# A change to a kernel

A Trainium2 kernel in raw Bass. Each change is traced through the code before it is run; then its result is given, and at the end why.

## The inputs

From the reference program:

~~~python
D_MODEL = 1024
BATCH = 1
SEQ = 512
DEPTH = 2
N_A = DEPTH // 2
N_B = DEPTH - N_A
POOL_WINDOWS = (2, 4, 8, 16)
N_POOL_GROUPS = len(POOL_WINDOWS)
GROUP_CH = D_MODEL // N_POOL_GROUPS
HEAD_DIM = 64
N_Q_HEADS = D_MODEL // HEAD_DIM
N_KV_HEADS = 4
Q_PER_KV = N_Q_HEADS // N_KV_HEADS
WINDOW = 128
BLOCK = 128
ROPE_THETA = 10000.0
ATTN_SCALE = 1.0 / math.sqrt(HEAD_DIM)
NEG_INF = -1e30
D_FF = 2816
CONV_WIDTH = 3
RMS_EPS = 1e-6
N_MIXERS = 2
N_A_LAYERS = (DEPTH + 1) // 2
N_B_LAYERS = DEPTH // 2
NORM_EPS = 1e-5
D_FF_2 = 4 * D_MODEL
N_MOD = 6
S5_WIDTH = D_MODEL
S5_GROUP = 16
S5_GROUPS = S5_WIDTH // S5_GROUP
S5_STATE = 64
S5_CHUNK = 128
S5_DT_MIN = 0.001
S5_DT_MAX = 0.1
M2_D_INNER = 2 * D_MODEL
M2_HEADDIM = 64
M2_HEADS = M2_D_INNER // M2_HEADDIM
M2_GROUPS = 4
M2_HPG = M2_HEADS // M2_GROUPS
M2_STATE = 128
M2_CONV = 4
M2_CHUNK = 128
M2_CONV_DIM = M2_D_INNER + 2 * M2_GROUPS * M2_STATE
M2_IN_DIM = M2_D_INNER + M2_CONV_DIM + M2_HEADS
M2_DT_MIN = 0.001
def setup_inputs(seed=0):
    out = dict(first_inputs(seed))
    for name, value in second_inputs(seed + 1).items():
        if name != "x":
            out[name + "_2"] = value
    return out
def setup_inputs(seed=0):
    import zlib
    import numpy as np
    out = dict(_drawn_inputs(seed))
    spreads = {}
    factors = {'ffn_conv_b': 3.481,
     'norm_mix_g_2': 5.718,
     'norm_mlp_g_2': 3.869,
     's5_lambda_re_2': 64.0,
     's5_lambda_im_2': 64.0,
     's5_log_dt_2': 64.0,
     's5_b_re_2': 64.0,
     's5_b_im_2': 64.0,
     's5_c_re_2': 64.0,
     's5_c_im_2': 64.0,
     's5_b_glu_2': 8.0,
     'm2_conv_b_2': 43.194,
     'm2_d_2': 52.16,
     'm2_norm_g_2': 25.917}
    for name, (base, spread) in spreads.items():
        noise = np.random.default_rng([zlib.crc32(name.encode()), seed]).standard_normal(out[name].shape)
        drawn = base * np.exp(spread * noise) if base else spread * noise
        out[name] = jnp.asarray(drawn.astype(out[name].dtype))
    for name, factor in factors.items():
        out[name] = (out[name] * factor).astype(out[name].dtype)
    return out
~~~

## The kernel

This version passes the check below. Parts that the changes do not touch are left out, as marked.

~~~python
from contextlib import ExitStack, contextmanager
import numpy as np
import concourse.bass as bass
from concourse import mybir
P = 128
T = 512
D = 1024
DC = D // P
FF = 2816
FC = FF // P
FH = FC // 2
MC = 4 * D // P
MH = MC // 2
DI = 2 * D
ZC = DI // P
XC = (DI + 2 * 4 * P) // P
NH2 = DI // 64
NB = T // P
TILE = 16 * P
HALF = FH * P
EPS_A, EPS_B = 1e-6, 1e-5
# ... lines 22 to 49 left out
for _name, _cols in [
# ... lines 51 to 54 left out
    ("m2_conv_b", XC), ("m2_d", ZC), ("m2_norm", ZC), ("dt_bias", 1), ("a_log", 1), ("sinks", 16),
# ... lines 56 to 69 left out
    def after(self, k=1):
# ... lines 71 to 84 left out
def build(nc, weights, ada, vecs, consts, x_in, pos_in, s5_b, s5_c, out, stop=None):
    f32, f32r, i32 = mybir.dt.float32, mybir.dt.float32r, mybir.dt.int32
    ALU, ACT, AX = mybir.AluOpType, mybir.ActivationFunctionType, mybir.AxisListType
    ADD, SUB, MUL, MAX = ALU.add, ALU.subtract, ALU.mult, ALU.max
# ... lines 89 to 93 left out
    KB = 1024
# ... lines 95 to 97 left out
    a_hi, a_lo = place("a_hi", 16 * T, f32r), place("a_lo", 16 * T, f32r)
# ... lines 99 to 105 left out
    sq, sqsum, rstd = place("sq", 2 * T), place("sqsum", T), place("rstd", T)
# ... lines 107 to 109 left out
    ident, perm, ones = place("ident", P), place("perm", P), place("ones", P)
# ... lines 111 to 139 left out
    zt, xbc = place("zt", ZC * T, offset=A0), place("xbc", XC * T, offset=A0 + 32 * KB)
    xdt, xdtd = place("xdt", NB * T, offset=H0), place("xdtd", NB * T, offset=H0 + 8 * KB)
    prev = place("prev", 3 * T, offset=H0 + 16 * KB)
    b_tok, cbm = place("b_tok", T, offset=H0 + 22 * KB), place("cbm", T, offset=H0 + 24 * KB)
    ea, ytmp = place("ea", 2 * T, offset=H0 + 26 * KB), place("ytmp", T, offset=H0 + 30 * KB)
    yg = place("yg", 4 * T, offset=S0 + 4 * KB)
# ... lines 146 to 154 left out
    ps = nc.psum_tensor("ps", [P, 8 * T], f32).__enter__()
    def bank(b, cols=T, p0=0, p1=P, off=0):
        return ps[p0:p1, b * T + off:b * T + off + cols]
    NORM, MOD = 4, 5
    def v(name, col=0, p=P):
        a, n = VECS[name]
        if isinstance(col, int):
            assert col < n
            return vec[0:p, a + col:a + col + 1]
        return vec[0:p, bass.ds(col + a, 1)]
# ... lines 165 to 167 left out
    def chunk(t, c, n=1):
        return t[:, c * T:(c + n) * T] if isinstance(c, int) else t[:, bass.ds(c * T, n * T)]
# ... lines 170 to 172 left out
    def sem(name):
        if name not in sems:
            sems[name] = nc.semaphore(name).__enter__()
        return sems[name]
# ... lines 177 to 204 left out
    def _(sp):
# ... lines 206 to 215 left out
        for name, tiles, width, _ in phases:
# ... lines 217 to 226 left out
            if name == "pool":
                sp.dma_start(ident[:, :], consts[:, 0:P]).then_inc(sem("ident_landed"), 16)
# ... lines 229 to 240 left out
    def _(pe):
# ... lines 242 to 244 left out
        def products(dst, o, rhs_hi, rhs_lo, start, last):
            nc.tensor.matmul(dst, w_hi[:, o:o + P], rhs_hi, start=start, stop=False)
            nc.tensor.matmul(dst, w_hi[:, o:o + P], rhs_lo, start=False, stop=False)
            return nc.tensor.matmul(dst, w_lo[:, o:o + P], rhs_hi, start=False, stop=last)
# ... lines 249 to 262 left out
        def ada_sum():
            col = C["ada"].now() * 2 + MOD * T
            pe.wait_ge(ada_summed, C["ada"].after())
            for m in range(2):
                last = nc.tensor.matmul(ps[:, bass.ds(col + m, 1)], ada_acc[:, m * P:(m + 1) * P], ones[:, 0:1],
# ... lines 268 to 291 left out
        def norm_sum_matmul():
# ... lines 293 to 296 left out
            nc.tensor.matmul(bank(NORM), ones[:, :], sqsum[:, :], start=True, stop=True).then_inc(norm_sum, 1)
            C["sum"].after()
        def ffn(layer, hb):
            ab = 2 * FH * layer
            phase(f"ffn{layer}_in_a", DC, 2, h_hi, h_lo, h_ready, hb, "in_a")
            phase(f"ffn{layer}_out_a", FH, 1, a_hi, a_lo, a_ready, ab, "out_a")
            phase(f"ffn{layer}_in_b", DC, 2, h_hi, h_lo, h_ready, hb, "in_b")
            phase(f"ffn{layer}_out_b", FH, 1, a_hi, a_lo, a_ready, ab + FH, "out_b")
# ... lines 305 to 315 left out
        for grp in range(4):
# ... lines 317 to 337 left out
        linear_tile("kproj", DC, 2, a_hi, a_lo, h_ready, phase_base)
# ... lines 339 to 341 left out
        for n in range(NB):
            for k in range(DC):
                t0, o = k * T + n * P, u * TILE + k * 256
                nc.tensor.matmul(bank(n, 256), a_hi[:, t0:t0 + P], w_hi[:, o:o + 256], start=(k == 0), stop=False)
                nc.tensor.matmul(bank(n, 256), a_hi[:, t0:t0 + P], w_lo[:, o:o + 256], start=False, stop=False)
                last = nc.tensor.matmul(bank(n, 256), a_lo[:, t0:t0 + P], w_hi[:, o:o + 256],
# ... lines 348 to 355 left out
        def scores(i):
# ... lines 357 to 359 left out
            for hh in range(4):
                h = 4 * gkv + hh
                p0, c0, k0 = 64 * (h % 2), (h // 2) * T + n * P, gkv * (P + T) + n * P
                last = nc.tensor.matmul(bank(hh % 2, 256, off=256 * (hh // 2)), q[p0:p0 + 64, c0:c0 + P],
# ... lines 364 to 367 left out
        for i in range(UNITS):
# ... lines 369 to 373 left out
            for kb_ in range(2):
                for hh in range(4):
                    o = (i % 2) * 1024 + hh * 256 + kb_ * P
                    last = nc.tensor.transpose(bank(2 + kb_, P, off=hh * P), s_sb[:, o:o + P], ident[:, :])
# ... lines 378 to 400 left out
        for half in range(2):
            pe.wait_ge(sem("b_bar_done"), half + 1)
            for j in range(DC):
                last = nc.tensor.transpose(bank(6 + j // 4, P, off=(j % 4) * P),
                                           b_bar[:, half * 1024 + j * P:half * 1024 + (j + 1) * P], ident[:, :])
# ... lines 406 to 410 left out
        S = {"bu": Count(1), "ub": Count(), "h": Count(), "y": Count(2)}
        def inputs5(j):
# ... lines 413 to 415 left out
            for i in range(4):
                rhs = ub[32 * i:32 * i + 32, j * P:(j + 1) * P]
                for half in range(2):
                    last = nc.tensor.matmul(bank(i, P, off=half * P),
# ... lines 420 to 429 left out
                    c0 = part * 1024 + (4 * j + i) * 32
                    last = nc.tensor.matmul(bank(6 + j % 2, P, 32 * i, 32 * i + 32), c_mat[:, c0:c0 + 32],
                                            p5[j % 2][k][:, i * P:(i + 1) * P], start=(k == 0), stop=(k == 3))
            last.then_inc(sem("y5_done"), 1)
        def block5(more):
            for j in range(DC):
                if j < DC - 2 or more:
                    inputs5((j + 2) % DC)
                outputs5(j)
        inputs5(0)
        inputs5(1)
        with rounds(pe, NB - 1, *[(c, DC) for c in S.values()]):
            block5(True)
        block5(False)
        phase("s5_glu", DC, 2, h_hi, h_lo, h_ready, 40)
        norm_sum_matmul()
        if stop == "x5":
            return
        def mlp(layer):
            ab = 4 * FH + 2 * MH * layer
            hb = 48 + 16 * layer
            phase(f"mlp{layer}_in_a", DC, 2, h_hi, h_lo, h_ready, hb)
            phase(f"mlp{layer}_out_a", MH, 1, a_hi, a_lo, a_ready, ab)
            phase(f"mlp{layer}_in_b", DC, 2, h_hi, h_lo, h_ready, hb)
            phase(f"mlp{layer}_out_b", MH, 1, a_hi, a_lo, a_ready, ab + MH)
            norm_sum_matmul()
        mlp(0)
        if stop == "x6":
            return
        for k_ in ("act", "dve"):
            pe.wait_ge(acc_free[k_], freed[k_]["m2_dt"])
        linear_tile("m2_dt", DC, 1, h_hi, h_lo, h_ready, 56)
        pe.wait_ge(sem("dt_copied"), 1)
        phase("m2_z", DC, 2, h_hi, h_lo, h_ready, 56)
        pe.wait_ge(sem("acs_done"), 1)
        for k_, row in enumerate((acs_row, dt_row)):
            for c in range(NB):
                last = nc.tensor.transpose(bank(6, 32, off=k_ * P + c * 32), row[0:32, c * P:(c + 1) * P], ident[0:32, 0:32])
        last.then_inc(sem("rows_t"), 1)
        nc.tensor.matmul(bank(7, P), ones[0:32, :], diag[0:32, :], start=True, stop=True).then_inc(sem("alast_done"), 1)
        phase("m2_xbc", DC, 2, h_hi, h_lo, h_ready, 56)
        pe.wait_ge(sem("acs_split"), 1)
        for k_ in ("act", "dve"):
# ... lines 473 to 497 stand in the diff
            pe.wait_ge(sem("cb_copied"), grp + 1)
            def spread(hh):
                n = 8 * grp + hh
                if hh >= 2:
                    pe.wait_ge(sem("diff_done"), n - 1)
                    pe.wait_ge(sem("ea_done"), n - 1)
                pick = ident_r[0:32, n:n + 1].broadcast_to([32, P])
                nc.tensor.matmul(bank(hh % 2), pick, acs_hi[0:32, :], start=True, stop=False)
                nc.tensor.matmul(bank(hh % 2), pick, acs_lo[0:32, :], start=False, stop=True).then_inc(sem("bc_done"), 1)
            spread(0)
            spread(1)
            for hh in range(8):
                n, pair, q_ = 8 * grp + hh, 4 * grp + hh // 2, hh // 2
                if hh % 2 == 0:
                    if q_ >= 2:
                        pe.wait_ge(sem("y_summed"), pair - 1)
                    for c in range(1, NB):
                        last = nc.tensor.matmul(bank(4 + q_ % 2, P, off=c * P), prev[:, (c - 1) * T + q_ * P:(c - 1) * T + (q_ + 1) * P],
                                                blk(Cf, c), start=True, stop=True)
                    last.then_inc(sem("off_done"), 1)
                if hh < 6:
                    spread(hh + 2)
                pe.wait_ge(sem("m_ready"), n + 1)
                p0 = 64 * (hh % 2)
                for c in range(NB):
                    last = nc.tensor.matmul(bank(2 + q_ % 2, P, p0, p0 + 64, off=c * P),
# ... lines 524 to 534 stand in the diff
            return
        mlp(1)
    @block.scalar
    def _(act):
        g, split = Count(), Count()
        C = {k: Count() for k in ("norm", "sq", "x", "hf", "conv", "prod", "qraw", "land0", "land1")}
        C["free_dve"] = Count(2)
        def split_hi():
            if split.n >= total:
                return
            u = split.n % 2
            act.wait_ge(raw_landed[u], C[f"land{u}"].after(16))
            if split.n >= 2:
                act.wait_ge(tile_done, split.now() + 2)
            nc.scalar.activation(w_hi[:, u * TILE:(u + 1) * TILE], raw[:, u * TILE:(u + 1) * TILE],
                                 ACT.Copy).then_inc(w_hi_done, 1)
            split.after()
        def tiles(name, body, *counts, splits=False):
            def step():
                if not splits:
                    split_hi()
                act.wait_ge(tile_done, tile_at(g.now()))
                body(g.n % 2)
                g.after()
            left = TILES[name]
            n = (left - (2 if split.n + left > total else 0)) // 2
            with rounds(act, n, (g, 2), (split, 2), (C["land0"], 16), (C["land1"], 16),
                        *[(c, 2 * per) for c, per in counts]):
                step()
                step()
            for _ in range(left - 2 * n):
                step()
        def square(src, slot, **scaled):
            act.wait_ge(sq_added, C["sq"].now())
            nc.scalar.activation(chunk(sq, slot), src, ACT.Square, **scaled).then_inc(sq_ready, 1)
            C["sq"].after()
        def norm_start():
            C["sq"].n = 9 * C["norm"].n
        def norm_std(eps, scale=1.0):
            act.wait_ge(norm_sum, C["norm"].after())
            nc.scalar.activation(rstd[:, :], bank(NORM), ACT.Sqrt, bias=eps, scale=scale).then_inc(std_done, 1)
        def x_squares():
            norm_start()
# ... lines 578 to 580 left out
        def split_norm(dst, shift=None):
            for c in range(DC):
                act.wait_ge(hf_done, C["hf"].after())
                b = 0.0 if shift is None else shift(c)
                nc.scalar.activation(chunk(dst, c), chunk(tg, c % 2), ACT.Identity, bias=b).then_inc(h_hi_done, 1)
# ... lines 586 to 594 left out
        for c in range(DC):
            act.wait_ge(sem("pool_df"), c + 1)
            nc.scalar.activation(chunk(dd_hi, c), chunk(f, c), ACT.Copy).then_inc(sem("pool_dhi"), 1)
        norm_start()
        for grp in range(4):
            act.wait_ge(tile_done, grp + 1)
            for m in range(2):
                square(bank(2 * (grp % 2) + m), m, scale=v("pool_scale", 2 * grp + m))
            for m in range(2):
                ins = nc.scalar.activation(chunk(f, 2 * grp + m), bank(2 * (grp % 2) + m), ACT.Identity,
                                           scale=v("pool_scale", 2 * grp + m))
# ... lines 606 to 614 left out
        def ffn(layer):
            wcol, bcol = 3 * 2 * FC * layer, 2 * FC * layer
            hidden = Count()
            def conv_glu(u):
                j = hidden.now()
                for m, t in ((0, tg), (1, tv)):
                    nc.scalar.activation(chunk(t, u), bank(2 * u + m), ACT.Identity,
                                         scale=v("conv_w", j + (wcol + 2 * 2 * FC + m * FC)),
                                         bias=v("conv_b", j + (bcol + m * FC))).then_inc(conv_pre, 1)
# ... lines 624 to 627 left out
                nc.scalar.activation(chunk(a_hi, slot.now()), chunk(gl, u), ACT.Copy).then_inc(a_hi_done, 1)
# ... lines 629 to 631 left out
            def copy_out(u):
                nc.scalar.activation(chunk(f, out_chunk.now()), bank(2 * u), ACT.Copy).then_inc(acc_free["act"], 1)
# ... lines 634 to 651 left out
            norm_std(EPS_A if layer == 0 else EPS_B)
# ... lines 653 to 656 left out
        nc.scalar.activation(cosT[:, :], sinT[:, :], ACT.Sin, scale=0.5).then_inc(sem("half_sin"), 1)
        nc.scalar.activation(chunk(tv, 1), sinT[:, :], ACT.Sin).then_inc(sem("full_sin"), 1)
        split_norm(a_hi)
        split_norm(h_hi)
        rope_done, qraw = sem("rope_done"), sem("qraw")
        def copy_raw(u):
            for m in range(2):
                act.wait_ge(rope_done, C["qraw"].now())
                nc.scalar.activation(chunk(tg, m), bank(2 * u + m), ACT.Copy).then_inc(qraw, 1)
# ... lines 666 to 669 left out
        for m in range(2):
            nc.scalar.activation(chunk(tg, m), bank(2 * (g.n % 2) + m), ACT.Copy).then_inc(qraw, 1)
        for m in range(2):
            act.wait_ge(rope_done, m + 1)
            for half in range(2):
                dst0 = (2 * m + half) * (P + T) + P
                for to in range(2):
                    ins = nc.scalar.activation(kdup[64 * to:64 * to + 64, dst0:dst0 + T],
                                               sq[64 * half:64 * half + 64, m * T:(m + 1) * T], ACT.Copy)
# ... lines 679 to 682 left out
        for n in range(NB):
            ins = nc.scalar.activation(v_tok[:, (n + 1) * 256:(n + 2) * 256], bank(n, 256), ACT.Copy)
# ... lines 685 to 688 left out
        def exps(i):
            b = (i % 2) * 24
            act.wait_ge(sem("nm_ready"), i + 1)
            for hh in range(4):
                o = (i % 2) * 1024 + hh * 256
                nc.scalar.activation(s_sb[:, o:o + 256], s_sb[:, o:o + 256], ACT.Exp,
                                     bias=mx[:, b + 4 + hh:b + 5 + hh], accum_out=mx[:, b + 12 + hh:b + 13 + hh])
            nc.scalar.activation(mx[:, b + 16:b + 20], mx[:, b + 8:b + 12], ACT.Exp).then_inc(sem("exp_done"), 1)
        exps(0)
        for i in range(4 * NB):
# ... lines 699 to 702 left out
            nc.scalar.activation(p_t[:, (i % 2) * 1024:(i % 2) * 1024 + 512], bank(2), ACT.Copy).then_inc(sem("pt_a"), 1)
# ... lines 704 to 706 left out
            nc.scalar.activation(as3(h_hi[:, :], DC)[:, 2 * gkv:2 * gkv + 2, n * P:(n + 1) * P],
                                 as3(bank(6, 256), 2), ACT.Copy).then_inc(sem("o_hi"), 1)
        o_chunk = Count()
        def copy_f(u):
            for m in range(2):
                square(bank(2 * u + m), m)
            for m in range(2):
                ins = nc.scalar.activation(chunk(f, o_chunk.now() + m), bank(2 * u + m), ACT.Copy)
# ... lines 715 to 730 left out
        def copy_u(u):
            for m in range(2):
                ins = nc.scalar.activation(chunk(f, u_chunk.now() + m), bank(2 * u + m), ACT.Copy)
# ... lines 734 to 739 left out
        nc.scalar.activation(sv(7), sv(4), ACT.Tanh, scale=0.5)
        nc.scalar.activation(sv(8), sv(3), ACT.Sin)
        nc.scalar.activation(sv(9), sv(3), ACT.Sin, scale=0.5).then_inc(sem("s5_funcs"), 1)
        tiles("s5_in", copy_u, (u_chunk, 2))
        act.wait_ge(sem("turns_done"), 1)
        nc.scalar.activation(sin5[:, :], turn5[:, :], ACT.Sin, scale=6.283185)
        nc.scalar.activation(cos5[:, :], turn5[:, :], ACT.Sin, scale=3.1415925).then_inc(sem("tables"), 1)
        for half in range(2):
            act.wait_ge(sem("b_t_psum"), half + 1)
            nc.scalar.activation(b_t[:, half * 1024:(half + 1) * 1024], ps[:, 6 * T:8 * T], ACT.Copy).then_inc(sem("b_t_done"), 1)
        S = {"done": Count(), "used": Count(2)}
        act.wait_ge(sem("turns_used"), 1)
        nc.scalar.activation(as3(ub[:, :], DC), as3(f[:, :], DC)[:, :, 0:P], ACT.Copy).then_inc(sem("ub_ready"), DC)
        def block5(b):
            for j in range(DC):
# ... lines 755 to 757 left out
                nc.scalar.activation(as3(bu5[j % 2][:, :], 4), as3(ps[:, 0:4 * T], 4)[:, :, 0:2 * P],
                                     ACT.Copy).then_inc(sem("bu_copied"), 1)
                if b is not None:
                    nc.scalar.activation(ub[:, j * P:(j + 1) * P], f[:, bass.ds(b * P + (j * T + P), P)],
                                         ACT.Copy).then_inc(sem("ub_ready"), 1)
# ... lines 763 to 766 left out
        for c in range(DC):
# ... lines 768 to 771 left out
            nc.scalar.activation(chunk(h_hi, c), chunk(gl, c % 2), ACT.Copy).then_inc(h_hi_done, 1)
        oc, xw = Count(), Count(freed["dve"]["s5_glu"])
        def glu(u):
            j = oc.now()
            nc.scalar.activation(chunk(tg, u), bank(2 * u), ACT.Identity, bias=v("b_glu", j)).then_inc(sem("glu_pre"), 1)
            nc.scalar.activation(chunk(tv, u), bank(2 * u + 1), ACT.Sigmoid, bias=v("b_glu", j + DC)).then_inc(sem("glu_pre"), 1)
# ... lines 778 to 782 left out
        norm_std(EPS_B)
# ... lines 784 to 786 left out
        def mlp(layer):
            ar = Count(4 * FH + 2 * MH * layer)
            rsq = Count(2 * MH * layer)
            def relu(u):
# ... lines 791 to 793 left out
                for t in (tg, tv):
                    act.wait_ge(sem("relu_sq"), rsq.after())
                    nc.scalar.activation(chunk(a_hi, hc.now()), chunk(t, u), ACT.Copy).then_inc(a_hi_done, 1)
# ... lines 797 to 812 left out
                    norm_start()
                    tiles(f"mlp{layer}_out_b", squares, (oc, 1), (xw, 1), (C["sq"], 1))
            norm_std(EPS_B)
        mlp(0)
        split_norm(h_hi, lambda c: mod[:, ADA + c:ADA + c + 1])
        if stop == "x6":
            return
        split_hi()
        act.wait_ge(tile_done, tile_at(g.n))
        act.wait_ge(h_ready, 64)
        nc.scalar.activation(tg[0:32, 0:T], bank(2 * (g.n % 2), T, 0, 32), ACT.Identity, bias=v("dt_bias", 0, 32)).then_inc(sem("dt_copied"), 1)
        nc.scalar.activation(small32, v("a_log", 0, 32), ACT.Exp).then_inc(sem("a_exp"), 1)
        g.after()
        act.wait_ge(sem("dt_abs"), 1)
        nc.scalar.activation(tg[0:32, T:2 * T], gl[0:32, 0:T], ACT.Exp, scale=-1.0).then_inc(sem("dt_exp"), 1)
        act.wait_ge(sem("dt_onep"), 1)
        nc.scalar.activation(tv[0:32, 0:T], tv[0:32, T:2 * T], ACT.Ln).then_inc(sem("dt_ln"), 1)
        zc = Count()
        def silu_z(u):
            nc.scalar.activation(chunk(zt, zc.now()), bank(2 * u), ACT.Silu).then_inc(sem("xbc_done"), 1)
            nc.scalar.activation(chunk(zt, zc.now() + 1), bank(2 * u + 1), ACT.Silu).then_inc(acc_free["act"], 1)
            zc.after(2)
        tiles("m2_z", silu_z, (zc, 2))
        act.wait_ge(sem("acs_done"), 1)
        act.wait_ge(sem("ident_landed"), 16)
        nc.scalar.activation(ident_r[0:32, :], ident[0:32, 0:32], ACT.Copy)
        nc.scalar.activation(acs_hi[0:32, :], acs_row[0:32, :], ACT.Copy).then_inc(sem("acs_hi_done"), 1)
        act.wait_ge(sem("rows_t"), 1)
        nc.scalar.activation(sq[:, 0:256], bank(6, 256), ACT.Copy).then_inc(sem("rows_copied"), 1)
        act.wait_ge(sem("decay_arg"), 1)
        nc.scalar.activation(decay, decay, ACT.Exp)
        nc.scalar.activation(cdec[:, :], bank(7, P), ACT.Exp, scale=float(D)).then_inc(sem("cdec_done"), 1)
        xc, xd, fd, gc = Count(), Count(ZC // 2), Count(freed["dve"]["m2_xbc"]), Count(2 * FH * 2)
        def conv_silu(u):
            act.wait_ge(sem("xbc_done"), xd.now(2))
            for m, t in ((0, tg), (1, tv)):
                nc.scalar.activation(chunk(t, u), bank(2 * u + m), ACT.Identity, scale=v("m2_conv_w", xc.now() + (3 * XC + m)),
                                     bias=v("m2_conv_b", xc.now() + m)).then_inc(conv_pre, 1)
            split_hi()
            act.wait_ge(gate_conv, gc.after())
            nc.scalar.activation(chunk(xbc, xc.now()), chunk(tg, u), ACT.Silu).then_inc(sem("xbc_done"), 1)
            act.wait_ge(acc_free["dve"], fd.after())
            nc.scalar.activation(chunk(xbc, xc.now() + 1), chunk(tv, u), ACT.Silu).then_inc(sem("xbc_done"), 1)
# ... lines 856 to 869 stand in the diff
                act.wait_ge(sem("diff_done"), n + 1)
                nc.scalar.activation(lmat[n % 3], lmat[n % 3], ACT.Exp).then_inc(sem("exp2_done"), 1)
                if q_ >= 2 and hh % 2 == 0:
# ... lines 873 to 878 stand in the diff
                    act.wait_ge(sem("y_summed"), 4 * (grp + 1))
# ... lines 880 to 890 stand in the diff
            square(chunk(x, oc.now()), (u + FIRST["m2_out"]) % 2)
            oc.after()
        norm_start()
        tiles("m2_out", squares, (oc, 1), (xw, 1), (C["sq"], 1))
        norm_std(EPS_B)
        split_norm(h_hi, lambda c: mod[:, ADA + 24 + c:ADA + 25 + c])
        if stop == "x7":
            return
        mlp(1)
    @block.vector
    def _(dve):
        g, split = Count(), Count()
        C = {k: Count() for k in ("norm", "step", "hi", "lo", "conv", "a_hi", "x", "qraw", "ada", "landed")}
        def mark(ins):
            ins.then_inc(dve_step, 1)
            return C["step"].after()
        def split_lo():
            if split.n >= total:
                return
            u = split.n % 2
            dve.wait_ge(w_hi_done, split.after())
            o = slice(u * TILE, (u + 1) * TILE)
            nc.vector.tensor_tensor(w_lo[:, o], raw[:, o], w_hi[:, o].bitcast(f32), SUB).then_inc(w_split, 1)
        def ada_product():
            dve.wait_ge(ada_landed, C["landed"].after(16))
            dve.wait_ge(ada_used, C["ada"].after())
            for i in range(2 * DC):
                k, o = i // 2, slice(i % 2 * P, i % 2 * P + P)
                w, c = ada_w[:, k * 2 * P + i % 2 * P:k * 2 * P + i % 2 * P + P], cond[:, k:k + 1]
                if k == 0:
                    ins = nc.vector.tensor_scalar(ada_acc[:, o], w, c, None, MUL)
                else:
                    dve.wait_ge(dve_step, C["step"].now(1))
                    ins = nc.vector.scalar_tensor_tensor(ada_acc[:, o], w, c, ada_acc[:, o], MUL, ADD)
                if i < 2 * DC - 1:
                    mark(ins)
            ins.then_inc(ada_summed, 1)
        def tiles(name, body, *counts, ada=None, splits=False):
            steps, at_end = ADA_STEPS[ada] if ada else ((), False)
            def step(with_ada):
                if not splits:
                    split_lo()
                body(g.n % 2)
# ... lines 934 to 946 left out
        def norm_rstd():
            dve.wait_ge(std_done, C["norm"].after())
            at_ = mark(nc.vector.reciprocal(rstd[:, :], rstd[:, :]))
            dve.wait_ge(dve_step, at_)
        def norm_x(gains, dst_hi, dst_lo, shift=None):
            def lo(c):
# ... lines 953 to 955 left out
                if shift is None:
                    ins = nc.vector.tensor_tensor(*args, chunk(dst_hi, c).bitcast(f32), SUB)
                else:
                    ins = nc.vector.scalar_tensor_tensor(*args, shift(c), chunk(dst_hi, c).bitcast(f32), ADD, SUB)
                ins.then_inc(h_ready, 1)
            for c in range(DC):
                dve.wait_ge(h_ready, C["lo"].now())
                nc.vector.scalar_tensor_tensor(chunk(tg, c % 2), chunk(x, c), gains(c), rstd[:, :],
# ... lines 964 to 967 left out
        def post_norm(gain_name, col):
            norm_rstd()
            steps = []
            for c in range(DC + 1):
                if c < DC:
                    steps.append(mark(nc.vector.scalar_tensor_tensor(
                        chunk(f, c), chunk(f, c), v(gain_name, col + c), rstd[:, :], MUL, MUL)))
# ... lines 975 to 982 left out
        for c in range(DC):
            at_h.append(mark(nc.vector.scalar_tensor_tensor(hp3[:, c, 16:], chunk(x, c), v("mix_pre", c), rstd[:, :], MUL, MUL)))
        dve.wait_ge(sem("edge_landed"), 16)
        w3 = [as3(w[:, :], 2) for w in win]
        def pool_lo(grp):
            for c in (2 * grp, 2 * grp + 1):
                dve.wait_ge(sem("pool_dhi"), c + 1)
                nc.vector.tensor_tensor(chunk(dd_lo, c), chunk(f, c), chunk(dd_hi, c).bitcast(f32), SUB).then_inc(pool_d, 1)
        for grp in range(4):
# ... lines 992 to 1004 left out
            for k in range(2):
                nc.vector.scalar_tensor_tensor(chunk(f, 2 * grp + k), src[:, k, 16:], 1.0 / w, hp3[:, 2 * grp + k, 16:],
                                               MUL, SUB).then_inc(sem("pool_df"), 1)
# ... lines 1008 to 1020 left out
        def ffn(layer):
            wcol = 3 * 2 * FC * layer
            hidden = Count()
            def conv_glu(u):
# ... lines 1025 to 1039 left out
                dve.wait_ge(a_hi_done, C["a_hi"].after())
                nc.vector.tensor_tensor(chunk(a_lo, slot.now()), chunk(gl, u), chunk(a_hi, slot.now()).bitcast(f32),
                                        SUB).then_inc(a_ready, 1)
# ... lines 1043 to 1052 left out
            for half in "ab":
                slot = Count()
                tiles(f"ffn{layer}_in_{half}", conv_glu, (hidden, 1), (slot, 1), (C["conv"], 2), (C["step"], 2), (C["a_hi"], 1),
# ... lines 1056 to 1067 left out
        def chain(ins):
            dve.wait_ge(dve_step, mark(ins))
# ... lines 1070 to 1072 left out
        chain(nc.vector.tensor_scalar(cosT[:, :], cosT[:, :], MAGIC, None, SUB))
# ... lines 1074 to 1077 left out
        norm_x(lambda c: v("kv_norm", c), a_hi, a_lo)
# ... lines 1079 to 1111 left out
        def weigh(i):
# ... lines 1113 to 1116 left out
            chain(nc.vector.reciprocal(m4(5), m4(3)))
            rec = m4(5).rearrange("p (a o) -> p a o", o=1).broadcast_to([P, 4, 256])
            nc.vector.tensor_tensor(sb4, sb4, rec, MUL).then_inc(sem("p_ready"), 1)
        def output_lo(i):
            n, gkv = divmod(i, 4)
            dve.wait_ge(sem("o_hi"), i + 1)
            dst = (slice(None), slice(2 * gkv, 2 * gkv + 2), slice(n * P, (n + 1) * P))
            nc.vector.tensor_tensor(as3(h_lo[:, :], DC)[dst], as3(bank(6, 256), 2), as3(h_hi[:, :], DC)[dst].bitcast(f32),
                                    SUB).then_inc(sem("o_split"), 1)
# ... lines 1126 to 1149 left out
        chain(nc.vector.scalar_tensor_tensor(mod[:, :], bank(MOD, 2 * ADA, off=2), float(D), vs("ada_b", 0, 2 * ADA), MUL, ADD))
# ... lines 1151 to 1170 left out
        TS(5, sv(3), MAGIC, None, SUB)
# ... lines 1172 to 1179 left out
        chain(nc.vector.reciprocal(sv(11), sv(11)))
        STT(11, sv(7), 2.0, sv(11), MUL, MUL)
        TS(12, sv(6), 1.0, 3e38, SUB, ALU.min)
        TT(13, sv(1), sv(4), ALU.is_equal)
        TT(11, sv(11), sv(12), SUB)
# ... lines 1185 to 1195 left out
        chain(nc.vector.reciprocal(sv(14), sv(14)))
# ... lines 1197 to 1202 left out
        TT(16, sv(16), sv(17), SUB)
# ... lines 1204 to 1208 left out
        for half, (x_, y_, op) in enumerate(((br, bi_, SUB), (bi_, br, ADD))):
            dst = t3(b_bar[:, half * 1024:(half + 1) * 1024])
            chain(nc.vector.tensor_tensor(dst, x_, wide(15), MUL))
            chain(nc.vector.tensor_tensor(t3(b_tmp), y_, wide(16), MUL))
            nc.vector.tensor_tensor(dst, dst, t3(b_tmp), op).then_inc(sem("b_bar_done"), 1)
# ... lines 1214 to 1217 left out
        chain(nc.vector.tensor_scalar(cos5[:, :], turn5[:, :], MAGIC, MAGIC, ADD, SUB))
        nc.vector.tensor_tensor(turn5[:, :], turn5[:, :], cos5[:, :], SUB).then_inc(sem("turns_done"), 1)
# ... lines 1220 to 1224 left out
        S = {"bu": Count(1), "v": Count(), "scan": Count(1), "carry": Count(2), "y": Count(2)}
# ... lines 1226 to 1271 left out
        for c in range(DC):
            dve.wait_ge(h_hi_done, C["hi"].after())
            C["lo"].after()
            nc.vector.tensor_tensor(chunk(h_lo, c), chunk(gl, c % 2), chunk(h_hi, c).bitcast(f32), SUB).then_inc(h_ready, 1)
# ... lines 1276 to 1287 left out
        def mlp(layer):
            fa = Count(freed["act"][f"mlp{layer}_in_a"])
            def squared(u):
# ... lines 1291 to 1293 left out
                for t in (tg, tv):
                    dve.wait_ge(a_hi_done, C["a_hi"].after())
                    nc.vector.tensor_tensor(chunk(a_lo, hc.now()), chunk(t, u), chunk(a_hi, hc.now()).bitcast(f32), SUB).then_inc(a_ready, 1)
# ... lines 1297 to 1303 left out
            for half in "ab":
                hc, oc = Count(), Count()
                tiles(f"mlp{layer}_in_{half}", squared, (fa, 1), (hc, 2), (C["a_hi"], 2))
# ... lines 1307 to 1321 left out
        dve.wait_ge(sem("dt_exp"), 1)
        nc.vector.tensor_scalar(W_, E_, 1.0, None, ADD).then_inc(sem("dt_onep"), 1)
        dve.wait_ge(sem("dt_ln"), 1)
        chain(nc.vector.tensor_scalar(W_, W_, 1.0, None, SUB))
        chain(nc.vector.tensor_scalar(Ab, W_, 0.0, None, ALU.is_equal))
        chain(nc.vector.tensor_tensor(W_, W_, Ab, ADD))
        chain(nc.vector.tensor_tensor(L, L, Ab, ADD))
        chain(nc.vector.reciprocal(W_, W_))
        chain(nc.vector.tensor_tensor(L, L, E_, MUL))
        chain(nc.vector.tensor_tensor(L, L, W_, MUL))
        chain(nc.vector.scalar_tensor_tensor(dt_row[r32, :], V, 0.0, L, MAX, ADD))
        dve.wait_ge(sem("a_exp"), 1)
        chain(nc.vector.tensor_scalar(Ab, dt_row[r32, :], small32, -1.0, MUL, MUL))
        for c in range(NB):
            o = slice(c * P, (c + 1) * P)
            chain(nc.vector.tensor_tensor_scan(acs_row[r32, o], one_col[r32, :].broadcast_to([32, P]), Ab[:, o], 0.0, MUL, ADD))
        for c in range(NB):
            ins = nc.vector.tensor_scalar(diag[r32, c * 32:(c + 1) * 32], ident[r32, 0:32], acs_row[r32, (c + 1) * P - 1:(c + 1) * P], None, MUL)
        ins.then_inc(sem("acs_done"), 1)
        tiles("m2_z", nothing)
        dve.wait_ge(sem("acs_hi_done"), 1)
        dve.wait_ge(sem("rows_t"), 1)
        nc.vector.tensor_tensor(acs_lo[r32, :], acs_row[r32, :], acs_hi[r32, :].bitcast(f32), SUB).then_inc(sem("acs_split"), 1)
        dve.wait_ge(sem("rows_copied"), 1)
        dve.wait_ge(sem("alast_done"), 1)
        nc.vector.scalar_tensor_tensor(decay, bank(7, P), float(D), acs_t, MUL, SUB).then_inc(sem("decay_arg"), 1)
        xc = Count()
        def conv4(u):
            for s in (1, 2, 3):
                for m, t in ((0, tg), (1, tv)):
                    if s == 1:
                        dve.wait_ge(conv_pre, C["conv"].after())
                    else:
                        dve.wait_ge(dve_step, C["step"].now(0 if s == 3 and m else 1))
                    ins = nc.vector.scalar_tensor_tensor(
                        t[:, u * T + s:(u + 1) * T], ps[:, (2 * u + m) * T:(2 * u + m) * T + T - s],
                        v("m2_conv_w", xc.now() + ((3 - s) * XC + m)), t[:, u * T + s:(u + 1) * T], MUL, ADD)
                    if s < 3:
                        mark(ins)
                    else:
                        ins.then_inc(gate_conv if m == 0 else acc_free["dve"], 1)
            split_lo()
            xc.after(2)
# ... lines 1365 to 1371 stand in the diff
                nc.vector.tensor_tensor(as3(xdt[:, c * T:(c + 1) * T], 8), as3(bank(c), 8), d8, MUL).then_inc(sem("xdt_done"), 1)
            for c in range(NB - 1):
# ... lines 1374 to 1389 stand in the diff
                if n >= 3:
                    dve.wait_ge(sem("yd_done"), n - 2)
                for c in range(NB):
                    o = slice(c * P, (c + 1) * P)
                    ins = nc.vector.scalar_tensor_tensor(lmat[n % 3][:, o], bank(hh % 2, P, off=c * P), acs_t[:, c * 32 + n:c * 32 + n + 1],
                                                         causal[:, :], SUB, ALU.min)
                ins.then_inc(sem("diff_done"), 1)
            def sum_y(q_):
                pair = 4 * grp + q_
                dve.wait_ge(sem("off_done"), pair + 1)
                dve.wait_ge(sem("ea_done"), 2 * pair + 2)
                chain(nc.vector.tensor_tensor(ytmp[:, P:], bank(4 + q_ % 2, T - P, off=P), ea[:, (q_ % 2) * T + P:(q_ % 2 + 1) * T], MUL))
                dve.wait_ge(sem("yd_done"), 2 * pair + 2)
                if grp:
                    dve.wait_ge(sem("y_split"), 4 * (grp - 1) + q_ + 1)
                chain(nc.vector.scalar_tensor_tensor(chunk(yg, q_), chunk(xbc, pair), v("m2_d", pair), bank(2 + q_ % 2), MUL, ADD))
                yy = yg[:, q_ * T + P:(q_ + 1) * T]
                nc.vector.tensor_tensor(yy, yy, ytmp[:, P:], ADD).then_inc(sem("y_summed"), 1)
# ... lines 1408 to 1413 stand in the diff
                dve.wait_ge(sem("exp2_done"), n + 1)
                nc.vector.tensor_tensor(lmat[n % 3], lmat[n % 3], cbm[:, :], MUL).then_inc(sem("m_ready"), 1)
                if hh < 6:
                    differ(hh + 2)
# ... lines 1418 to 1432 stand in the diff
            xx = chunk(x, oc.now())
            nc.vector.scalar_tensor_tensor(xx, bank(2 * u), mod[:, bass.ds(oc.now() + (ADA + 16), 1)], xx, MUL, ADD).then_inc(acc_free["dve"], 1)
            oc.after()
        tiles("m2_out", residual, (oc, 1))
        modulation(1, 32, "norm_mlp")
        norm_mod(1, 24)
        if stop == "x7":
            return
        mlp(1)
        norm_rstd()
        for c in range(DC):
            nc.vector.scalar_tensor_tensor(chunk(x, c), chunk(x, c), v("final", c), rstd[:, :], MUL, MUL).then_inc(sem("y_ready"), 1)
    @block.gpsimd
    def _(gp):
        C = {k: Count() for k in ("norm", "gelu", "rope")}
        C["ada"] = Count(1)
        C["free_dve"] = Count(2)
        def norm_adds(loads=0):
            n = C["norm"].n
            if n:
                gp.wait_ge(norm_sum, n)
            gp.memset(sqsum[:, :], 0.0).then_inc(sq_added, 1)
            for c in range(DC):
                gp.wait_ge(sq_ready, DC * n + c + 1)
                gp.wait_ge(sq_added, 9 * n + c + 1)
                gp.tensor_tensor(sqsum[:, :], sqsum[:, :], chunk(sq, c % 2), ADD).then_inc(sq_added, 1)
                if c % 2 and c < 2 * loads:
                    ada_load()
            C["norm"].after()
        def ada_load():
            gp.wait_ge(ada_summed, C["ada"].after())
            gp.dma_start(ada_w[:, :], ada[bass.ds(C["ada"].now(1) * P, P), :]).then_inc(ada_landed, 16)
        gp.memset(ones[:, :], 1.0 / D).then_inc(sem("ones_set"), 1)
        gp.memset(ada_acc[:, :], 0.0).then_inc(ada_summed, 1)
        for k, (name, start) in enumerate(START.items()):
            gp.memset(gain[:, k:k + 1], 0.0).then_inc(sem(name), start)
        gp.memset(as3(hp[:, :], DC)[:, :, 0:16], 0.0)
        gp.memset(as3(win[0][:, :], 2)[:, :, 0:16], 0.0)
        gp.memset(as3(win[1][:, :], 2)[:, :, 0:16], 0.0).then_inc(sem("pads_zero"), 1)
        gp.dma_start(ada_w[:, :], ada[0:P, :]).then_inc(ada_landed, 16)
        gp.memset(tv[:, 0:1], 0.0).then_inc(acc_free["act"], 2)
        gp.memset(tv[:, 1:2], 0.0).then_inc(acc_free["dve"], 2)
        norm_adds()
# ... lines 1476 to 1506 left out
        def rope_add(dst, m):
            gp.wait_ge(sem("rope_parts"), C["rope"].after())
            gp.tensor_tensor(dst, chunk(tv, m), chunk(gl, m), ADD).then_inc(sem("rope_done"), 1)
# ... lines 1510 to 1534 left out
        S = {"in": Count(), "used": Count(2), "scan": Count(1), "dve": Count(), "y": Count(2), "gp": Count()}
        def add_inputs(j):
# ... lines 1537 to 1540 left out
            gp.tensor_tensor(w[2][:, :], w[2][:, :], w[3][:, :], SUB).then_inc(sem("v_ready"), 1)
        def rotate_out(j):
# ... lines 1543 to 1550 left out
            for half, op in enumerate((SUB, ADD)):
                ends = [as3(pp[2 * half + k][:, :], 4)[:, :, P - 1:P] for k in range(2)]
                dst = small[:, (18 + half) * 32 + 4 * j:(18 + half) * 32 + 4 * j + 4].rearrange("p (a o) -> p a o", o=1)
                ins = gp.tensor_tensor(dst, *ends, op)
# ... lines 1555 to 1572 left out
        def gate(grp, q_):
            n = 4 * grp + q_
            gp.wait_ge(sem("y_summed"), n + 1)
            gp.tensor_tensor(chunk(yg, q_), chunk(yg, q_), chunk(zt, n), MUL).then_inc(sem("gated"), 1)
        for grp in range(4):
            for q_ in range(4):
                gate(grp, q_)
# ... lines 1580 to 1587 left out
def pack_weights(i):
# ... lines 1589 to 1621 left out
    dt_cols = np.zeros((D, P), np.float32)
# ... lines 1623 to 1630 left out
def pack_vecs(i):
# ... lines 1632 to 1636 left out
    for name, key in [("mix_pre", "mix_pre_g"), ("mix_post", "mix_post_g"), ("pool_scale", "pool_scale"),
# ... lines 1638 to 1641 left out
                      ("m2_conv_b", "m2_conv_b_2"), ("m2_norm", "m2_norm_g_2"),
# ... lines 1643 to 1654 left out
def shape_constants():
# ... lines 1656 to 1658 left out
    edge = np.ones((4, 16), np.float32)
# ... lines 1660 to 1687 left out
def kernel(**inputs):
# ... lines 1689 to 1698 left out
    return np.ascontiguousarray(y.reshape(P, DC, T).transpose(2, 1, 0).reshape(1, T, D))
~~~

## The check

Each version is built for the chip and then run in the instruction-level simulator with its race detector on. The run must end, and the outputs must be finite and agree with the reference within bounds. A version can fail by a data race, a semaphore race, a deadlock, NaN or inf, wrong values, a read of memory that it has not written, or a refusal by the build. The simulator fills memory that was never written with NaN and refuses most reads of bytes that still belong to an earlier tile.

## Change 1, to the kernel above

~~~diff
--- before.py
+++ after.py
@@ -473,25 +473,31 @@
             pe.wait_ge(acc_free[k_], freed[k_]["m2_out"])
         pe.wait_ge(sem("xbc_done"), ZC // 2 + XC)
         pe.wait_ge(sem("cdec_done"), 1)
-        for grp in range(4):
+        def transposes(grp):
             Bf, Cf = 16 + grp, 20 + grp
             blk = lambda ch, c: xbc[:, ch * T + c * P:ch * T + (c + 1) * P]
+            if grp:
+                pe.wait_ge(sem("ea_done"), 8 * grp)
+                pe.wait_ge(sem("y_summed"), 4 * grp)
             for c in range(NB):
                 for q_ in range(4):
                     last = nc.tensor.transpose(bank(c, P, off=q_ * P), blk(4 * grp + q_, c), ident[:, :])
                 last.then_inc(sem("xt_done"), 1)
-            if grp:
-                pe.wait_ge(sem("gstd_done"), grp)
             for c in range(NB - 1):
-                last = nc.tensor.transpose(bank(4, P, off=c * P), blk(Bf, c), ident[:, :])
+                last = nc.tensor.transpose(bank(6, P, off=c * P), blk(Bf, c), ident[:, :])
             last.then_inc(sem("bt_done"), 1)
             for c in range(NB):
                 last = nc.tensor.matmul(bank(5, P, off=c * P), blk(Bf, c), blk(Cf, c), start=True, stop=True)
             last.then_inc(sem("cb_done"), 1)
+        def heads(grp):
+            Bf, Cf = 16 + grp, 20 + grp
+            blk = lambda ch, c: xbc[:, ch * T + c * P:ch * T + (c + 1) * P]
             pe.wait_ge(sem("bt_copied"), grp + 1)
             for c in range(NB - 1):
                 pe.wait_ge(sem("xdtd_done"), 3 * grp + c + 1)
-                nc.tensor.matmul(bank((6, 7, 4)[c]), b_tok[:, c * P:(c + 1) * P], xdtd[:, c * T:(c + 1) * T],
+                if c == 1:
+                    pe.wait_ge(sem("cb_copied"), grp + 1)
+                nc.tensor.matmul(bank(4 + c), b_tok[:, c * P:(c + 1) * P], xdtd[:, c * T:(c + 1) * T],
                                  start=True, stop=True).then_inc(sem("st_done"), 1)
             pe.wait_ge(sem("xdt_done"), NB * (grp + 1))
             pe.wait_ge(sem("prev_done"), 3 * (grp + 1))
@@ -524,11 +530,21 @@
                                             xdt[:, c * T + hh * 64:c * T + (hh + 1) * 64],
                                             lmat[n % 3][:, c * P:(c + 1) * P], start=True, stop=True)
                 last.then_inc(sem("yd_done"), 1)
+        def group_sum(grp):
             pe.wait_ge(sem("y_summed"), 4 * (grp + 1))
+            if grp:
+                pe.wait_ge(sem("gstd_done"), grp)
             for q_ in range(4):
                 pe.wait_ge(sem("gsq_done"), 4 * grp + q_ + 1)
-                last = nc.tensor.matmul(bank(4), ones[:, :], chunk(ea, q_ % 2), start=(q_ == 0), stop=(q_ == 3))
+                last = nc.tensor.matmul(bank(7), ones[:, :], chunk(ea, q_ % 2), start=(q_ == 0), stop=(q_ == 3))
                 last.then_inc(sem("gsum_done"), 1)
+        transposes(0)
+        heads(0)
+        for grp in range(1, 4):
+            transposes(grp)
+            group_sum(grp - 1)
+            heads(grp)
+        group_sum(3)
         phase("m2_out", ZC, 1, a_hi, a_lo, sem("y_split"), 0)
         norm_sum_matmul()
         if stop == "x7":
@@ -856,14 +872,14 @@
             xc.after(2)
             xd.after(2)
         tiles("m2_xbc", conv_silu, (xc, 2), (xd, 2), (fd, 1), (gc, 1), splits=True)
-        for grp in range(4):
+        def copies(grp):
             act.wait_ge(sem("bt_done"), grp + 1)
-            nc.scalar.activation(b_tok[:, 0:384], bank(4, 384), ACT.Copy).then_inc(sem("bt_copied"), 1)
+            nc.scalar.activation(b_tok[:, 0:384], bank(6, 384), ACT.Copy).then_inc(sem("bt_copied"), 1)
             act.wait_ge(sem("cb_done"), grp + 1)
             if grp:
                 act.wait_ge(sem("m_ready"), 8 * grp)
-                act.wait_ge(sem("gsum_done"), 4 * grp)
             nc.scalar.activation(cbm[:, :], bank(5), ACT.Copy).then_inc(sem("cb_copied"), 1)
+        def heads(grp):
             for hh in range(8):
                 n, pair, q_ = 8 * grp + hh, 4 * grp + hh // 2, hh // 2
                 p0 = 64 * (hh % 2)
@@ -873,6 +889,7 @@
                     act.wait_ge(sem("y_summed"), pair - 1)
                 nc.scalar.activation(ea[p0:p0 + 64, (q_ % 2) * T:(q_ % 2 + 1) * T], bank(hh % 2, T, p0, p0 + 64),
                                      ACT.Exp).then_inc(sem("ea_done"), 1)
+        def group_squares(grp):
             for q_ in range(4):
                 act.wait_ge(sem("gated"), 4 * grp + q_ + 1)
                 if q_ < 2:
@@ -880,11 +897,21 @@
                 else:
                     act.wait_ge(sem("gsum_done"), 4 * grp + q_ - 1)
                 nc.scalar.activation(chunk(ea, q_ % 2), chunk(yg, q_), ACT.Square).then_inc(sem("gsq_done"), 1)
+        def group_norm(grp):
             act.wait_ge(sem("gsum_done"), 4 * (grp + 1))
-            nc.scalar.activation(rstd[:, :], bank(4), ACT.Sqrt, bias=EPS_B, scale=D / 512.0).then_inc(sem("gstd_done"), 1)
+            nc.scalar.activation(rstd[:, :], bank(7), ACT.Sqrt, bias=EPS_B, scale=D / 512.0).then_inc(sem("gstd_done"), 1)
             for q_ in range(4):
                 act.wait_ge(sem("y_normed"), 4 * grp + q_ + 1)
                 nc.scalar.activation(chunk(a_hi, 4 * grp + q_), chunk(yg, q_), ACT.Copy).then_inc(sem("y_hi"), 1)
+        copies(0)
+        heads(0)
+        for grp in range(1, 4):
+            copies(grp)
+            group_squares(grp - 1)
+            group_norm(grp - 1)
+            heads(grp)
+        group_squares(3)
+        group_norm(3)
         oc, xw = Count(), Count(freed["dve"]["m2_out"])
         def squares(u):
             act.wait_ge(acc_free["dve"], xw.after())
@@ -1365,7 +1392,7 @@
         tiles("m2_xbc", conv4, (xc, 2), (C["conv"], 2), (C["step"], 4), splits=True)
         dve.wait_ge(sem("cdec_done"), 1)
         dve.wait_ge(sem("causal_landed"), 16)
-        for grp in range(4):
+        def token_major(grp):
             for c in range(NB):
                 dve.wait_ge(sem("xt_done"), 4 * grp + c + 1)
                 d8 = dt_t[:, c * 32 + 8 * grp:c * 32 + 8 * grp + 8].rearrange("p (a o) -> p a o", o=1).broadcast_to([P, 8, 64])
@@ -1374,16 +1401,28 @@
                 dve.wait_ge(sem("xdt_done"), 4 * grp + c + 1)
                 d8 = decay[:, c * 32 + 8 * grp:c * 32 + 8 * grp + 8].rearrange("p (a o) -> p a o", o=1).broadcast_to([P, 8, 64])
                 nc.vector.tensor_tensor(as3(xdtd[:, c * T:(c + 1) * T], 8), as3(xdt[:, c * T:(c + 1) * T], 8), d8, MUL).then_inc(sem("xdtd_done"), 1)
+        def group_norm(grp):
+            dve.wait_ge(sem("gstd_done"), grp + 1)
+            chain(nc.vector.reciprocal(rstd[:, :], rstd[:, :]))
+            for q_ in range(4):
+                n = 4 * grp + q_
+                nc.vector.scalar_tensor_tensor(chunk(yg, q_), chunk(yg, q_), v("m2_norm", n), rstd[:, :], MUL, MUL).then_inc(sem("y_normed"), 1)
+        def split_y(grp):
+            for q_ in range(4):
+                n = 4 * grp + q_
+                dve.wait_ge(sem("y_hi"), n + 1)
+                nc.vector.tensor_tensor(chunk(a_lo, n), chunk(yg, q_), chunk(a_hi, n).bitcast(f32), SUB).then_inc(sem("y_split"), 1)
+        def heads(grp):
             for c in range(NB - 1):
                 dve.wait_ge(sem("st_done"), 3 * grp + c + 1)
                 dst = prev[:, c * T:(c + 1) * T]
                 if c == 0:
-                    nc.vector.tensor_copy(dst, bank(6)).then_inc(sem("prev_done"), 1)
+                    nc.vector.tensor_copy(dst, bank(4)).then_inc(sem("prev_done"), 1)
                 else:
                     dve.wait_ge(sem("prev_done"), 3 * grp + c)
                     h8 = cdec[:, c * 32 + 8 * grp:c * 32 + 8 * grp + 8].rearrange("p (a o) -> p a o", o=1).broadcast_to([P, 8, 64])
                     chain(nc.vector.tensor_tensor(as3(ytmp[:, :], 8), as3(prev[:, (c - 1) * T:c * T], 8), h8, MUL))
-                    nc.vector.tensor_tensor(dst, ytmp[:, :], bank((6, 7, 4)[c]), ADD).then_inc(sem("prev_done"), 1)
+                    nc.vector.tensor_tensor(dst, ytmp[:, :], bank(4 + c), ADD).then_inc(sem("prev_done"), 1)
             def differ(hh):
                 n = 8 * grp + hh
                 dve.wait_ge(sem("bc_done"), n + 1)
@@ -1408,6 +1447,8 @@
                 dve.wait_ge(sem("y_summed"), pair + 1)
             differ(0)
             differ(1)
+            if grp:
+                split_y(grp - 1)
             dve.wait_ge(sem("cb_copied"), grp + 1)
             for hh in range(8):
                 n = 8 * grp + hh
@@ -1418,15 +1459,14 @@
                 if hh % 2 == 0 and hh:
                     sum_y(hh // 2 - 1)
             sum_y(3)
-            dve.wait_ge(sem("gstd_done"), grp + 1)
-            chain(nc.vector.reciprocal(rstd[:, :], rstd[:, :]))
-            for q_ in range(4):
-                n = 4 * grp + q_
-                nc.vector.scalar_tensor_tensor(chunk(yg, q_), chunk(yg, q_), v("m2_norm", n), rstd[:, :], MUL, MUL).then_inc(sem("y_normed"), 1)
-            for q_ in range(4):
-                n = 4 * grp + q_
-                dve.wait_ge(sem("y_hi"), n + 1)
-                nc.vector.tensor_tensor(chunk(a_lo, n), chunk(yg, q_), chunk(a_hi, n).bitcast(f32), SUB).then_inc(sem("y_split"), 1)
+        token_major(0)
+        heads(0)
+        for grp in range(1, 4):
+            token_major(grp)
+            group_norm(grp - 1)
+            heads(grp)
+        group_norm(3)
+        split_y(3)
         oc = Count()
         def residual(u):
             dve.wait_ge(tile_done, tile_at(g.now()))
~~~

### Trace

1. The diff, hunk by hunk.
- PE: the group body splits into `transposes` (banks 0-3, B tokens moved from bank 4 to bank 6, CB in bank 5), `heads` (states moved from banks 6, 7, 4 to 4, 5, 6) and `group_sum` (moved from bank 4 to bank 7). New waits are `ea_done` 8*grp, `y_summed` 4*grp, an early `cb_copied` and a relocated `gstd_done`. Order: T0 H0, then T1 S0 H1, T2 S1 H2, T3 S2 H3, S3.
- ACT: `copies` reads bank 6 and loses its `gsum_done` wait. The rest splits into `heads`, `group_squares` and `group_norm` (bank 7), with squares and norm of grp-1 between copies(grp) and heads(grp).
- DVE: `token_major`, `group_norm`, `split_y` and `heads`. `split_y(grp-1)` runs inside heads(grp), after `differ(1)`.

2. PE transposes(1), banks 0-3. Who may still read them? Bank 0 or 1 is read by `differ` and by the `ea` Exp. The `ea` Exp of a head follows `act.wait_ge(sem("diff_done"), n + 1)` on the same ACT queue, so `ea_done` 8 covers both readers of all eight heads. Banks 2-3 are read by the second instruction of `sum_y`, which is chained before the add that increments `y_summed`; 4 covers them. For grp 3 the values are 24 and 12, the same relation. Group 0 is covered by the `acc_free` waits for `m2_out` and `xbc_done`.

3. Bank 6. In group 0, the earlier reader is ACT's `rows_copied`. DVE waits `rows_copied` before `decay_arg`, ACT waits that before `cdec_done`, and PE waits `cdec_done` 1. In group 0's heads the c=2 state goes to bank 6 behind `pe.wait_ge(sem("bt_copied"), grp + 1)`, so the ACT copy is over. In transposes(1), the bank's last reader is DVE's c=2 add, counted by `prev_done` 3; PE waited for `3 * (grp + 1)` = 3 in heads(0). Closed.

4. Bank 5. CB(0) lands there, ACT copies it, and the c=1 state must not overtake the copy: `if c == 1: pe.wait_ge(sem("cb_copied"), grp + 1)` is exactly that wait. The odd-q off-diagonal product follows `prev_done` 3, after DVE's read. CB(1) follows `y_summed` 4, after `sum_y(3)` read bank 5.

5. Bank 4. The c=0 state of group 1 follows sum_y(2) by `y_summed` 4. In group 0 the previous tenant is NORM, read by ACT's Sqrt; `std_done`, DVE and `h_ready` lead from there to PE's m2 phases. The off products come after `prev_done`, hence after the `tensor_copy` from bank 4.

6. Bank 7. Its old readers, `decay_arg` and `cdec`, are both behind `cdec_done`. After that, only `group_sum` writes it: states now reach `4 + 2` = 6 at most. The four products are consecutive on PE with `start=(q_ == 0)`, so no other group clears their bits. The PSUM page of the Trainium skill says a second `first_mm` in a bank and quadrant would clear an open group's bits; none occurs here. Group 1's sum waits `gstd_done` 1, after ACT's Sqrt read.

7. Could the new order deadlock? First boundary:
- PE T1 needs `ea_done` 8 and `y_summed` 4, both from heads(0) of ACT and DVE, which need nothing later than PE H0.
- ACT copies(1) needs `bt_done` 2, `cb_done` 2, and `m_ready` 8 from DVE heads(0).
- DVE token_major(1) needs `xt_done` 5..8, then group_norm(0) waits `gstd_done` 1.
- ACT squares(0) needs `gated` 1..4. GpSimd waits only on `y_summed`, so these arrive. For q_=2 it waits `gsum_done` 1 and for q_=3 `gsum_done` 2, which PE S0 gives after `gsq_done` 1 and 2.
- ACT takes `gsum_done` 4, gives `gstd_done` 1; DVE gives `y_normed` 1..4; ACT gives `y_hi` 1..4 and enters heads(1).
- PE H1 needs `bt_copied` 2, `xdtd_done` 4..6, `cb_copied` 2, then `prev_done` 6 from DVE heads(1).
- DVE then meets `differ(0)` with `bc_done` 9 from PE's spread, and `split_y(0)` with `y_hi`, already on its way.
No cycle. A middle boundary with grp 2 shifts each constant by one group.

8. The `yg` chunks now live into the next group. Does heads(1) overwrite them early? `sum_y(0)` of group 1 waits `y_split` `4 * (grp - 1) + q_ + 1` = 1. The increment is in `split_y(0)`, which stands before the head loop on that same queue, so the wait is satisfiable, and it also follows ACT's copy through `y_hi`. With grp 3 and q_=3 it waits for 12, supplied by split_y(2). After the loop `split_y(3)` brings `y_split` to 16 for the `m2_out` phase.

9. The `ea` buffer. squares(0) overwrites slots 0 and 1 after `y_summed` 4. heads(1) writes `ea` again with no wait on PE's reads, except that group_norm(0) on ACT already passed `gsum_done` 4. The removed `gsum_done` wait in `copies` guarded none of the bytes `copies` now reads or writes.

10. `xdt`, `xdtd`, `b_tok`, `cbm`, `prev`. token_major(1) writes `xdt` after DVE passed `yd_done` 8 in sum_y(3), and `xdtd` after `st_done` 3. `b_tok` in copies(1) follows the state products: DVE's `st_done` waits precede `diff_done`, which ACT took in heads(0). `cbm` has `m_ready` 8. `prev` in heads(1) follows `off_done` 4. `ytmp` is read by the last add of `sum_y`, and the printed `dve.wait_ge(sem("y_summed"), pair + 1)` closes its reuse in heads(1).

11. `rstd`: ACT's Sqrt for group 1 comes after `y_normed` 4, so DVE's reads for group 0 are over. The reciprocal is chained before the four products.

12. Aliases. `xbc` sits at `A0 + 32 * KB`; the line defining `A0` is left out. If it is the base of `a_hi`, then `a_lo` chunk n covers `xbc` chunk n. split_y(0) writes chunks 0-3, read last by transposes(0) and sum_y of group 0; T1 reads chunks 4-7, and B and C chunks 16-23 lie past the sixteen. `a_hi` chunk n covers `zt` n, whose gate is over before the squares. No new overlap in either case.

13. `lmat[n % 3]`: `differ(0)` of group 1 has n=8 and waits `yd_done` 6, which frees n=5's slot. Its earlier position relative to `split_y` touches different buffers.

14. Names and legality. `heads` redefines `Bf`, `Cf` and `blk`; `differ` and `sum_y` stay inside DVE `heads`, closing over its `grp`. Each of the moved semaphores keeps one incrementing engine. `chain` counts in program order, so its moved uses keep consistent values. PSUM operands remain one per VectorE instruction, and the widths 384 and 512 fit a bank.

15. The end: S3 waits `y_summed` 16, which implies `ea_done` 32, so `m2_out` may take banks 0 and 2, and the norm sum may take bank 4.

16. No printed line leaves an access unordered or a wait unmet. The riskiest new access is the c=1 state written into CB's bank 5, closed by `pe.wait_ge(sem("cb_copied"), grp + 1)`; next comes `yg` reuse, closed by the `y_split` wait behind split_y(grp-1). Remaining doubt rests on the left-out placements. The forecast is a pass.

Verdict before the run: it passes the check (chance of passing: 91 in 100).

### Result

The version passed the check.

## Why change 1 passed

A near version failed with a data race:

~~~text
PsumBankConflict: PSUM bank conflict (core 0): PE WRITE(ps) and the earlier Activation READ(ps) both use PSUM bank 1, partitions 64-95, and nothing orders them: the earlier instruction is Activation instruction #923 and engine PE is only synchronized with Activation instructions through #922.
Prior Instruction I-8220 : ACT Activation out=[dt.float32@ea_124_set+66048:[[1024, 64], [1, 512]]] in=[dt.float32@ps_set+262656:[[4096, 64], [1, 512]], 0, 1, 0] func=ActivationFunctionType.Exp  update:S[ea_done]++1
[cut]
~~~

From that version to this one:

~~~diff
--- before.py
+++ after.py
@@ -477,4 +477,7 @@
             Bf, Cf = 16 + grp, 20 + grp
             blk = lambda ch, c: xbc[:, ch * T + c * P:ch * T + (c + 1) * P]
+            if grp:
+                pe.wait_ge(sem("ea_done"), 8 * grp)
+                pe.wait_ge(sem("y_summed"), 4 * grp)
             for c in range(NB):
                 for q_ in range(4):
~~~

The weakest place is where PE enters the next group. `transposes(grp)` writes banks 0 to 3 while ACT and DVE may still be reading the last heads. Before the change, each group ended with its sum, and PE waited there on `y_summed` `4 * (grp + 1)`. `sum_y` itself waits on `ea_done` `2 * pair + 2`, which is 8 for pair 3. That sum now follows the next transposes, so the two new lines must restore the order.

The near version lacks `pe.wait_ge(sem("ea_done"), 8 * grp)` and `pe.wait_ge(sem("y_summed"), 4 * grp)`. Its message names a PE write to bank 1, partitions 64-95, against Activation #923, an Exp that updates `ea_done`. This is likely the `ea` Exp of head 7, which reads partitions 64-127 of bank 1. PE's last `m_ready` wait, 8, reaches only the `lmat` Exp of that head, issued just before it and likely #922.

The message gives the rule: accesses by two engines to one bank and the same partitions must be ordered. The PSUM page of the Trainium skill agrees per bank and quadrant, and reports wrong data on the chip. `y_summed` 4 also covers banks 2 and 3, which `sum_y` reads. The printed message does not show that conflict.

The trace in hindsight. The forecast was right. Step 2 decided it: `ea_done` 8 and `y_summed` 4 clear banks 0-3 before `transposes(1)`. The closing step ranks bank 5 as the riskiest access, while the near run broke at bank 1, which step 2 had already closed. Step 12 rests on the left-out `A0` line, and step 2's remark on group 0 on the left-out `freed` counts. The pass settles both doubts for the simulator only.

To carry over. When a block is moved later on one engine, list the waits that leave with it, and check that the work now issued earlier still waits for the last reader of each PSUM bank it writes, including a reader issued after the last instruction already waited for.
